# A change to a kernel

A Trainium2 kernel in raw Bass. Each change is traced through the code before it is run; then its result is given, and at the end why.

## The inputs

From the reference program:

~~~python
D_MODEL = 1024
BATCH = 1
SEQ = 256
DEPTH = 2
CTX_LEN = 256
GRID_W = 64
N_MOD = 9
D_FF = 2816
NORM_EPS = 1e-6
RWKV_HEAD = 64
D_RWKV = 3 * D_MODEL // 4
RWKV_HEADS = D_RWKV // RWKV_HEAD
DECAY_RANK = 64
ICLR_RANK = 64
GATE_RANK = 128
DECAY_SCALE = 0.606531
GN_EPS = 64e-5
D_FOURIER = D_MODEL // 4
FOURIER_GROUPS = 4
FOURIER_GROUP = D_FOURIER // FOURIER_GROUPS
D_A_IN = 3 * D_RWKV + DECAY_RANK + ICLR_RANK + GATE_RANK
D_EVEN_IN = D_A_IN + D_FOURIER
D_MIX_EVEN = D_RWKV + D_FOURIER
D_CONV = 3 * D_MODEL // 4
CONV_WIDTH = 31
POOL_WIDTHS = (2, 4, 8, 16)
D_POOL = D_MODEL // 4
POOL_GROUP = D_POOL // len(POOL_WIDTHS)
D_ODD_IN = 2 * D_CONV + D_POOL
D_MIX_ODD = D_CONV + D_POOL
DN_ALPHA = (2.0 * DEPTH) ** 0.25
DN_BETA = (8.0 * DEPTH) ** -0.25
LN_EPS = 1e-5
RG_WIDTH = D_MODEL
RG_BLOCKS = 16
RG_BLOCK = RG_WIDTH // RG_BLOCKS
CONV_W = 4
RG_C = 8.0
GLA_HEADS = 4
GLA_DK = (D_MODEL // 2) // GLA_HEADS
GLA_DV = D_MODEL // GLA_HEADS
GLA_RANK = 16
MLA_V = 128
def setup_inputs(seed=0):
    out = dict(first_inputs(seed))
    for name, value in second_inputs(seed + 1).items():
        if name != "x":
            out[name + "_2"] = value
    return out
def setup_inputs(seed=0):
    import zlib
    import numpy as np
    out = dict(_drawn_inputs(seed))
    spreads = {}
    factors = {'ctx': 3.627,
     'c_ctx': 5.616,
     'e_k_k': 6.907,
     'e_gn_w': 6.038,
     'e_gn_b': 8.0,
     'o_conv_b': 8.0,
     'o_cnorm_g': 4.989,
     'o_pool_scale': 3.985,
     'mod_b_2': 4.684,
     'conv_b_2': 8.0,
     'rg_ba_2': 31.733,
     'rg_bx_2': 8.0,
     'gla_wa2_2': 3.402,
     'gla_ba_2': 8.0,
     'gla_norm_g_2': 8.0,
     'q_norm_g_2': 8.0,
     'kv_norm_g_2': 8.0}
    for name, (base, spread) in spreads.items():
        noise = np.random.default_rng([zlib.crc32(name.encode()), seed]).standard_normal(out[name].shape)
        drawn = base * np.exp(spread * noise) if base else spread * noise
        out[name] = __import__('jax').numpy.asarray(drawn.astype(out[name].dtype))
    for name, factor in factors.items():
        out[name] = (out[name] * factor).astype(out[name].dtype)
    return out
~~~

## The kernel

This version passes the check below. Parts that the changes do not touch are left out, as marked.

~~~python
from contextlib import ExitStack
import numpy as np
import concourse.bass as bass
from concourse import mybir
ALU = mybir.AluOpType
ACT = mybir.ActivationFunctionType
AX = mybir.AxisListType
F32 = mybir.dt.float32
I32 = mybir.dt.int32
P = 128
D = 1024
DT = D // P
S = 256
# ... lines 14 to 18 left out
PRE = 4
# ... lines 20 to 23 left out
HD = 64
# ... lines 25 to 44 left out
    parts, at, n = [], {}, 0
    def add(name, a):
        nonlocal n
        full = np.zeros((P, a.shape[1]), np.float32)
        full[:a.shape[0]] = a
        parts.append(full)
        at[name] = (n, a.shape[1])
        n += a.shape[1]
# ... lines 53 to 75 left out
        both = np.concatenate([pick(u) for u in up], 1)
# ... lines 77 to 101 left out
        for of in names:
# ... lines 103 to 107 left out
        self.eng, self.sem, self.n = eng, sem, 0
# ... lines 109 to 115 left out
def build(nc, t, out, table_at, stop=None):
    stop = STOP if stop is None else stop
    with ExitStack() as ctx:
        def sb(name, shape, dt=F32):
            return ctx.enter_context(nc.sbuf_tensor(name, shape, dt))
        def sem(name):
            return ctx.enter_context(nc.semaphore(name))
# ... lines 123 to 132 left out
        SIL = sb("SIL", [P, 2, 2 * S])
        RS = sb("RS", [P, 2 * S])
# ... lines 135 to 138 left out
        PSF = ctx.enter_context(nc.psum_tensor("PS", [P, 8 * 512], F32))
        PS = [PSF[:, 512 * i:512 * (i + 1)] for i in range(8)]
# ... lines 141 to 154 left out
        def vec(name, i, n=1):
            a = VEC_AT[name] + i
            return VEC[:, a:a + n]
# ... lines 158 to 169 left out
        s_w = [sem(f"weights_loaded{i}") for i in range(2)]
        s_mm = sem("dense_tile_done")
        s_ev = sem("dense_tile_read")
# ... lines 173 to 176 left out
        s_xr = sem("x_ready")
# ... lines 178 to 182 left out
        count = {"w": 0, "t": PRE, "silu": 0}
        def ffn(gu, down, T, groups, mod, k, scale):
            tiles = 2 if T == S else 4
            sec = dict(kind="ffn", gu=gu.rearrange("(k p) n -> p k n", p=P), down=down.rearrange("(k p) n -> p k n", p=P),
                       T=T, groups=groups, w0=count["w"], t0=count["t"], silu0=count["silu"], per=tiles, mod=mod, k=k,
                       scale=scale)
# ... lines 189 to 216 left out
        def wide(c, kt, cols=2 * P):
            return wslot(c)[:, 0:kt * cols].rearrange("p (k n) -> p k n", k=kt)
# ... lines 219 to 241 left out
        YO = X[:, 1, 0:RT]
# ... lines 243 to 268 left out
        def bank(t, s, g=0):
# ... lines 270 to 345 left out
        def rwkv_ups(sp, t1):
            sp.wait_ge(s_mm, t1)
            sp.dma_start(WUP[0:HD], t["e_w_up"][0].rearrange("d r n -> r d n")).then_inc(s_mix, 16)
            sp.dma_start(WUP[HD:P], t["e_a_up"][0].rearrange("d r n -> r d n")).then_inc(s_mix, 16)
        def proj_pe(pe, mm, sec, rhs):
            idx = sec["t0"]
            for j, (src, tiles) in enumerate(sec["chunks"]):
                c = sec["w0"] + j
                pe.wait_ge(s_w[c % 2], 32 * (c // 2 + 1))
                kt, n_ = src.shape[1], src.shape[2]
                for q in tiles:
                    pe.wait_ge(s_ev, idx - 3)
                    x = rhs(idx - sec["t0"])
                    m_ = min(P, n_ - q * P)
                    for k in range(kt):
                        last = mm(PS[idx % 4][0:m_, 0:S], wide(c, kt, n_)[:, k, q * P:q * P + m_], x(k),
                                  start=(k == 0), stop=(k == kt - 1))
                    last.then_inc(s_mm, 1)
                    idx += 1
# ... lines 365 to 489 left out
        def rwkv_pe(pe, mm, ph):
# ... lines 491 to 515 left out
            for r in range(3):
                if r:
                    pe.wait_ge(s_pa if r == 1 else s_post, 1)
                for g in range(3):
                    pe.wait_ge(s_ev, idx - 3)
                    src = YO if r == 0 else PT1
# ... lines 522 to 545 left out
            pe.wait_ge(s_ev, m["pc"]["t0"])
            proj_pe(pe, mm, m["pc"], lambda i: lambda k: ZO[:, k])
        def rwkv_scan_act(act, A, seq):
# ... lines 549 to 574 left out
            for n in range(n0, n0 + CH):
# ... lines 576 to 594 left out
                for t in range(NT):
                    act.wait_ge(s_pp[t], e_pe.after(n, "KBT"))
                    A(part(KHT, t), flat(t, 1, 0), ACT.Copy)
                    A(part(BHT, t), flat(t, 1, 1), ACT.Copy, scale=-1.0).then_inc(s_va[t], 1)
                for t in range(NT):
                    act.wait_ge(s_pp[t], e_pe.after(n, "VT"))
                    A(part(VT1, t), flat(t, 1, 0), ACT.Copy)
                    vt = flat(t, 1, 0).rearrange("p (q f e) -> p q f e", q=TQ, f=2)
                    for f in range(2):
                        for g in range(2):
                            ins = A(cols4(VT0)[half(g), qs(t), f], vt[half(f), :, g], ACT.Copy)
# ... lines 606 to 618 left out
        def rwkv_act(act, A, link, ph):
            m = mixers["rwkv"]
            nsh = 0
            for seq in range(2):
                sec = m["pa" if seq == 0 else "pb"]
                n_tiles = sec["t1"] - sec["t0"]
                for i in range(n_tiles):
                    idx = sec["t0"] + i
                    act.wait_ge(s_mm, idx + 1)
                    if seq == 1 and i >= 20:
                        A(U_[:, i - 20], PS[idx % 4][:, 0:S], ACT.Copy).then_inc(s_ev, 1)
# ... lines 630 to 632 left out
                    A(ZP[:, nsh % 2, 1:S + 1], PS[idx % 4][:, 0:S], ACT.Copy).then_inc(s_ev, 1)
# ... lines 634 to 636 left out
                for d in range(2):
                    for q in range(RT):
# ... lines 639 to 642 left out
                        A(SG[:, i % 2], PS[idx % 4][:, 0:S], ACT.Sigmoid, bias=vec("e_w0", RT * d + q))\
                            .then_inc(s_ev, 1)
                        act.wait_ge(s_mm, idx + 2)
                        A(KA[d][:, q], PS[(idx + 1) % 4][:, 0:S], ACT.Sigmoid, bias=vec("e_a0", RT * d + q))\
# ... lines 647 to 661 left out
            for g in range(3):
                act.wait_ge(s_mm, idx + 1)
                ins = A(PT2[:, 2 * g:2 * g + 2], PS[idx % 4][:, :].rearrange("p (a b) -> p a b", a=2), ACT.Sqrt,
                        bias=eps["gn"], scale=1.0 / HD)
                ins.then_inc(s_ev, 1)
                idx += 1
            A(GD, GD, ACT.Sigmoid).then_inc(s_pa, 1)
            idx = m["post"] + 12
            for tt in range(2):
                act.wait_ge(s_mm, idx + 1)
                A(F1[:, tt], PS[idx % 4][:, :].rearrange("p (a b) -> p a b", a=2), ACT.Copy).then_inc(s_ev, 1)
                idx += 1
        def rwkv_scan_dve(dve, V, seq):
            lat = seq == 1
            eye = tab("eye64")
            def mask(name):
                return tab(name).rearrange("p (d e) -> p d e", d=2).unsqueeze(1).to_broadcast([P, TQ, 2, HD])
            def out(dst, t, s):
                return V.tensor_copy(cols4(dst)[:, qs(t)], outs(t, s))
            def out_and_eye(dst, t, s):
                return V.tensor_tensor(cols4(dst)[:, qs(t)], outs(t, s),
                                       eye.unsqueeze(1).unsqueeze(1).to_broadcast([P, TQ, 2, HD]), ALU.add)
# ... lines 684 to 700 left out
            for n in range(n0, n0 + CH):
                more = n + 1 < n0 + CH
                for t in range(NT):
# ... lines 704 to 706 left out
                    V.tensor_tensor(cols4(N2I)[:, qs(t)], cols4(N2)[:, qs(t)],
                                    eye.unsqueeze(1).unsqueeze(1).to_broadcast([P, TQ, 2, HD]), ALU.add)\
# ... lines 709 to 747 left out
                for t in range(NT):
# ... lines 749 to 754 left out
                    V.tensor_tensor(cols4(MST)[:, qs(t)], cols4(MST)[:, qs(t)],
                                    WC[:, n % 2, qs(t)].unsqueeze(3).to_broadcast([P, TQ, 2, HD]), ALU.mult)\
# ... lines 757 to 763 left out
        def rwkv_scan_pool(pool, seq):
            lat = seq == 1
            G = nc.gpsimd
            def chunk(n, d):
                c = n % CH if d == 0 else CH - 1 - n % CH
                return slice(c * HD, (c + 1) * HD)
# ... lines 770 to 785 left out
            def with_eye(t, n):
                pool.wait_ge(s_vf[t], e_masked.after(n, "MD"))
                G.tensor_tensor(cols4(IMD)[:, qs(t)], cols4(MD)[:, qs(t)],
                                tab("eye64").unsqueeze(1).unsqueeze(1).to_broadcast([P, TQ, 2, HD]), ALU.add)\
# ... lines 790 to 796 left out
            for n in range(n0, n0 + CH):
# ... lines 798 to 803 left out
                for name, of, to in (("ETR", ETR, ETI), ("ET2", ET2, ET2I)):
                    for t in range(NT):
                        pool.wait_ge(s_vd[t], e_dve.after(n, name))
                        G.tensor_tensor(cols4(to)[:, qs(t)], cols4(of)[:, qs(t)],
                                        tab("eye64").unsqueeze(1).unsqueeze(1).to_broadcast([P, TQ, 2, HD]), ALU.add)\
# ... lines 809 to 816 left out
        def rwkv_dve(dve, V, link, ph):
            m = mixers["rwkv"]
            DS = 0.606531
            link(V.tensor_scalar(MU[:, 0], vec("e_mu", 0, 20), -1.0, 1.0, ALU.mult, ALU.add))
            link(V.tensor_scalar(MU[:, 1], vec("e_mu", 0, 20), 0.5, None, ALU.mult))
            link(V.tensor_scalar(OKA[:, :], vec("e_k_a", 0, RT), -1.0, 1.0, ALU.mult, ALU.add))
# ... lines 823 to 828 left out
            for seq in range(2):
                sec = m["pa" if seq == 0 else "pb"]
                kinds = list(range(6, 19)) if seq == 0 else list(range(20))
                for i, f in enumerate(kinds):
                    idx = sec["t0"] + i
# ... lines 834 to 843 left out
                for d in range(2):
                    for q in range(RT):
# ... lines 846 to 851 left out
                        else:
                            link(V.tensor_scalar(P65[:, :, 1:HD + 1], ts4, -DS, None, ALU.mult))
                            V.tensor_tensor(Q_[1][:, q], P65[:, :, HD:HD + 1].to_broadcast([P, 4, HD + 1]), P65,
# ... lines 855 to 858 left out
                for d in range(2):
                    for q in range(RT):
                        ins = V.tensor_scalar(KD[d][:, q], KA[d][:, q], vec("e_k_a", q), OKA[:, q:q + 1], ALU.mult,
# ... lines 862 to 864 left out
                for q in range(RT):
                    ins = V.tensor_scalar(K_[:, q], K_[:, q], vec("e_k_k", q), None, ALU.mult)
# ... lines 867 to 893 left out
            for q in range(RT):
                ins = V.tensor_scalar(YO[:, q], YO[:, q], vec("e_gn_w", q), vec("e_gn_b", q), ALU.mult, ALU.add)
# ... lines 896 to 898 left out
            for q in range(RT):
                ins = V.tensor_scalar(PT1[:, q], PT1[:, q], vec("e_r_k", q), None, ALU.mult)
# ... lines 901 to 903 left out
                dve.wait_ge(s_mm, idx + 1)
                pv = PS[idx % 4][:, :].rearrange("p (a b) -> p a b", a=2)
                V.tensor_tensor(PT2[:, 2 * g:2 * g + 2], V_[:, 2 * g:2 * g + 2], pv, ALU.mult).then_inc(s_ev, 1)
                idx += 1
            dve.wait_ge(s_ev, idx)
            link(V.tensor_tensor(YO, YO, PT2, ALU.add))
            for g in range(3):
                dve.wait_ge(s_mm, idx + 1)
                pv = PS[idx % 4][:, :].rearrange("p (a b) -> p a b", a=2)
                V.tensor_tensor(ZO[:, 2 * g:2 * g + 2], YO[:, 2 * g:2 * g + 2], pv, ALU.mult).then_inc(s_ev, 1)
                idx += 1
            idx += 2
            dve.wait_ge(s_mm, idx + 1)
            V.tensor_copy(ZO[:, 6:8], PS[idx % 4][:, :].rearrange("p (a b) -> p a b", a=2)).then_inc(s_ev, 1)
            idx += 1
            dve.wait_ge(s_ev, idx)
            proj_add(dve, V, m["pc"])
        def proj_add(dve, V, sec):
            for i in range(DT):
                idx = sec["t0"] + i
                dve.wait_ge(s_mm, idx + 1)
                V.scalar_tensor_tensor(X[:, 0, i], PS[idx % 4][:, 0:S], HG[:, 0, i:i + 1], X[:, 0, i], ALU.mult,
                                       ALU.add).then_inc(s_ev, 1)
            dve.wait_ge(s_ev, sec["t1"])
        CW, CT_ = 31, 6
        UP = region(0, [CT_, S + CW - 1])
        CO = region(1716, [CT_, S])
        ZC = region(3328, [DT, S])
        PQ = region(5376, [2, S])
        POOLW = region(5888, [2, HD])
# ... lines 934 to 945 stand in the diff
            def cols(a):
# ... lines 947 to 955 stand in the diff
            def first(sp):
                sp.wait_ge(s_ev, m["pin"]["t0"])
                for g in range(4):
                    sp.dma_start(POOLW[(g % 2) * HD:(g % 2 + 1) * HD, g // 2], t["o_pool_w"][0, g]).then_inc(s_cw, 16)
                a, n_ = table_at["pool"]
                sp.dma_start(POOLM.rearrange("p a b c -> p (a b c)"), t["table"][:, a:a + n_]).then_inc(s_cw, 16)
            m["pin"]["first"] = first
            m["phases"] = conv_phases
# ... lines 964 to 1083 stand in the diff
        XAP = region(4096, [DT, S + 3])
        TH = region(4096, [DT, S])
        ST = region(4096, [4, 3, S])
        XC = region(6168, [DT, S])
        AR_ = region(8216, [DT, S])
        AI = region(10264, [DT, S])
        QG = region(12312, [4, S])
        KG = region(13336, [4, S])
        LA = region(14360, [4, S])
        YH = Y[:, :, S:2 * S]
        VTOK = X[:, 1].rearrange("p a b -> p (a b)").rearrange("p (t n) -> p t n", t=2)
        AF = ADAW[:, :, :, :].rearrange("p a b c -> p (a b c)")
        def spare(first, *shape):
            a = AF[:, first:first + int(np.prod(shape))]
            names = "abcd"[:len(shape)]
            return a.rearrange(f"p ({' '.join(names)}) -> p {' '.join(names)}", **dict(zip(names, shape)))
        RGW = spare(0, 2, DT, HD)
        WA2 = spare(1024, 512)
        QD, KI, KE = spare(1536, 4, S), spare(2560, 4, S), spare(3584, 4, S)
        KET = spare(4608, 2, 512)
        ZA = spare(5632, S)
        BC, DX = spare(6144, 4, S), spare(7168, 4, S)
        SCO = spare(7168, 4, 4, HD)
        RR = region(12312, [4, S])
        SPL = sb("SPL", [P, 5, DT])
        DEC = sb("DEC", [P, 4, 4])
        s_gw = sem("gla_weights_loaded")
        s_ga = sem("gla_scalar_step")
        def gla_plan():
            w = t["even_w_in_2"][0].rearrange("(k p) n -> p k n", p=P)
            def cols(a, n_=2 * P):
# ... lines 1115 to 1118 left out
            m["la"] = count["t"]
            m["rg"] = m["la"] + 4
            count["t"] = m["rg"] + 16
            m["pv"] = proj([(cols(3072 + 256 * j), pair) for j in range(4)])
            m["p2"] = proj([(cols(4096 + 256 * j), pair) for j in range(4)] + [(cols(1024 + 256 * j), pair) for j in range(4)])
            m["sc"] = count["t"]
            m["sq"] = m["sc"] + 1 + 2 + 8 + 8
            count["t"] = m["sq"] + 2
            wo = t["even_w_out_2"][0].rearrange("(k p) n -> p k n", p=P)
            m["pout"] = proj([(wo[:, :, 256 * j:256 * (j + 1)], pair) for j in range(4)])
            m["t1"] = count["t"]
            def first(sp):
                sp.wait_ge(s_acc, len(ADA_GROUPS))
                for g, name in enumerate(("rg_wa_2", "rg_wx_2")):
                    src = t[name][0].rearrange("(f b) i j -> b i f j", b=2)
                    for b in range(2):
                        sp.dma_start(RGW[b * HD:(b + 1) * HD, g], src[b]).then_inc(s_gw, 16)
# ... lines 1136 to 1139 left out
        def gla_phases(layer):
            m = mixers["gla"]
            n_y = n["y"]
            n_sp, n_xc, n_sp2, n_l, n_den, n_th, n_ls, n_be, n_qk = [bump("x") for _ in range(9)]
            n_pack, n_o = bump("x"), bump("x")
            e_done, ln_done, squared = 1, 2, 14
            def pe(pe, mm):
                pe.wait_ge(s_y, n_y)
                proj_pe(pe, mm, m["p1"], lambda i: lambda k: Y[:, k, 0:S])
# ... lines 1149 to 1156 left out
                pe.wait_ge(s_xr, n_xc)
                for f in range(DT):
                    for g in range(2):
                        pe.wait_ge(s_ev, idx - 3)
                        for b in range(2):
                            h = slice(b * HD, (b + 1) * HD)
# ... lines 1163 to 1166 left out
                idx = sec["t0"]
                for j in range(4):
                    c = sec["w0"] + j
                    pe.wait_ge(s_w[c % 2], 32 * (c // 2 + 1))
                    for tt in range(2):
                        pe.wait_ge(s_ev, idx - 3)
                        for k in range(DT):
                            last = mm(PS[idx % 4][:, 0:S], Y[:, k, tt * P:(tt + 1) * P], wide(c, DT)[:, k, :],
# ... lines 1175 to 1177 left out
                proj_pe(pe, mm, m["p2"], lambda i: lambda k: Y[:, k, 0:S])
                idx = m["sc"]
                pe.wait_ge(s_ev, idx)
                pe.wait_ge(s_xr, n_qk)
                for h in range(4):
                    for c in range(4):
                        tok = slice(c * HD, (c + 1) * HD)
# ... lines 1185 to 1189 left out
                for tt in range(2):
                    for h in range(4):
                        last = nc.tensor.transpose(PS[idx % 4][:, h * P:(h + 1) * P], KE[:, h, tt * P:(tt + 1) * P],
# ... lines 1193 to 1196 left out
                for h in range(4):
                    for par in range(2):
                        pe.wait_ge(s_ev, idx - 3)
                        r = slice(par * HD, (par + 1) * HD)
                        for tt in range(2 - par):
                            last = mm(PS[idx % 4][:, tt * S:(tt + 1) * S], KET[r, tt, h * P:(h + 1) * P],
                                      VTOK[r, tt, h * S:(h + 1) * S], start=True, stop=True)
# ... lines 1204 to 1206 left out
                for h in range(4):
                    for q in range(2):
                        pe.wait_ge(s_ev, idx - 3)
                        v = slice(h * S + q * P, h * S + (q + 1) * P)
# ... lines 1211 to 1228 left out
                pe.wait_ge(s_xr, n_o)
                proj_pe(pe, mm, m["pout"], lambda i: lambda k: Z16[:, k])
            def act(act, A, link):
                act.wait_ge(s_xr, n_sp)
                A(SPL[:, 1], SPL[:, 0], ACT.Exp, scale=-1.0).then_inc(s_ga, 1)
                act.wait_ge(s_ga, e_done)
                A(SPL[:, 2], SPL[:, 1], ACT.Ln, bias=eps["one"]).then_inc(s_ga, 1)
                idx = m["p1"]["t0"]
                for i in range(17):
                    act.wait_ge(s_mm, idx + 1)
                    b = PS[idx % 4][:, 0:S]
                    if i < 8:
                        A(XAP[:, i, 3:S + 3], b, ACT.Copy).then_inc(s_ev, 1)
                    elif i == 8:
                        A(ZA[0:16], b[0:16], ACT.Copy).then_inc(s_ev, 1)
                    elif i < 13:
                        A(QG[:, i - 9], b, ACT.Copy, scale=P ** -0.5).then_inc(s_ev, 1)
                    else:
                        A(KG[:, i - 13], b, ACT.Copy).then_inc(s_ev, 1)
                    idx += 1
                for h in range(4):
                    act.wait_ge(s_mm, idx + 1)
                    A(LA[:, h], PS[idx % 4][:, 0:S], ACT.Identity, bias=vec("gla_ba_2", h)).then_inc(s_ev, 1)
                    idx += 1
                for f in range(DT):
                    for g, (dst, name) in enumerate(((AR_, "rg_ba_2"), (AI, "rg_bx_2"))):
                        act.wait_ge(s_mm, idx + 1)
                        A(dst[:, f], PS[idx % 4][:, 0:S], ACT.Sigmoid, bias=vec(name, f)).then_inc(s_ev, 1)
                        idx += 1
                for i in range(24):
                    act.wait_ge(s_mm, idx + 1)
                    b = PS[idx % 4][:, 0:S]
                    if i < 8:
                        j, tt = i // 2, i % 2
                        A(VTOK[:, tt, j * S:(j + 1) * S], b, ACT.Copy).then_inc(s_ev, 1)
                    elif i < 16:
                        A(Z16[:, i], b, ACT.Silu).then_inc(s_ev, 1)
# ... lines 1266 to 1268 left out
                    if i == 0:
# ... lines 1270 to 1272 left out
                        A(DX, DX, ACT.Exp, scale=-1.0).then_inc(s_ga, 1)
                        act.wait_ge(s_ga, 4)
                        A(DX, DX, ACT.Ln, bias=eps["one"]).then_inc(s_ga, 1)
                    elif i == 2:
                        act.wait_ge(s_xr, n_l)
                        A(TH, AR_, ACT.Tanh, scale=-1.0).then_inc(s_ga, 1)
                        act.wait_ge(s_ga, 6)
                        A(AR_, AR_, ACT.Exp).then_inc(s_ga, 1)
                    elif i == 6:
                        act.wait_ge(s_xr, n_th)
                        A(TH, TH, ACT.Sqrt).then_inc(s_ga, 1)
                    elif i == 7:
                        act.wait_ge(s_xr, n_be)
                        A(QD, BC, ACT.Exp)
                        A(KI, BC, ACT.Exp, scale=-1.0)
# ... lines 1288 to 1290 left out
                act.wait_ge(s_ev, m["sq"])
                A(AI, AR_, ACT.Square).then_inc(s_ga, squared - 10)
                idx = m["sq"]
                for g in range(2):
                    act.wait_ge(s_mm, idx + 1)
                    A(RR[:, 2 * g:2 * g + 2], PS[idx % 4][:, :].rearrange("p (a b) -> p a b", a=2), ACT.Sqrt,
                      bias=eps["rms2"], scale=1.0 / S).then_inc(s_ev, 1)
                    idx += 1
            def dve(dve, V, link):
                def say(ins, k):
                    ins.then_inc(s_xr, 1)
                    dve.wait_ge(s_xr, k)
                lam = vec("rg_lam_2", 0, DT)
# ... lines 1304 to 1314 left out
                dve.wait_ge(s_ev, m["p1"]["t0"] + 8)
                for f in range(DT):
                    ins = V.tensor_scalar(XC[:, f], XAP[:, f, 0:S], vec("conv_w_2", f), vec("conv_b_2", f), ALU.mult,
                                          ALU.add)
                for k in range(1, 4):
                    link(ins)
                    for f in range(DT):
                        ins = V.scalar_tensor_tensor(XC[:, f], XAP[:, f, k:k + S], vec("conv_w_2", DT * k + f), XC[:, f],
# ... lines 1323 to 1340 left out
                for h in range(4):
                    bc = BC[:, h].rearrange("p (c e) -> p c e", c=4)
                    ins = V.tensor_tensor(DX[:, h].rearrange("p (c e) -> p c e", c=4),
                                          bc[:, :, HD - 1:HD].to_broadcast([P, 4, HD]), bc, ALU.subtract)
# ... lines 1345 to 1360 left out
                sv = SCO.rearrange("p h (c two) e -> p h c two e", two=2)
                for par in range(2):
                    r = slice(par * HD, (par + 1) * HD)
                    for h in range(4):
                        ins = V.scalar_tensor_tensor(sv[r, h, :, par], pv[r, h], 3.0e38,
                                                     tab("incl")[r, 0:HD].unsqueeze(1).to_broadcast([HD, 2, HD]), ALU.min,
# ... lines 1367 to 1369 left out
                for tt in range(2):
                    dve.wait_ge(s_mm, idx + 1)
                    V.tensor_copy(KET[:, tt], PS[idx % 4][:, :]).then_inc(s_ev, 1)
# ... lines 1373 to 1386 left out
                dve.wait_ge(s_ev, m["sq"] + 2)
# ... lines 1388 to 1392 left out
                for i in range(DT):
                    ins = V.scalar_tensor_tensor(Z16[:, 8 + i], AR_[:, i], vec("gla_norm_g_2", i % 2), Z16[:, 8 + i],
                                                 ALU.mult, ALU.mult)
                say(ins, n_o)
                proj_add(dve, V, m["pout"])
# ... lines 1398 to 1422 left out
        def mla_plan():
            w = t["odd_w_in_2"][0].rearrange("(k p) n -> p k n", p=P)
            m = dict(p1=proj([(w[:, :, 0:256], [0, 1]), (w[:, :, 256:448], [0, 1])]))
            m["nrm"] = count["t"]
            count["t"] += 2
            m["up"] = proj([(t["w_q_up_2"][0].rearrange("(k p) n -> p k n", p=P), list(range(16))),
                            (t["w_kv_up_2"][0].rearrange("(k p) n -> p k n", p=P), list(range(12)))])
            m["rot"] = count["t"]
            m["att"] = m["rot"] + 5
            count["t"] = m["att"] + 3 * NH
            wo = t["odd_w_out_2"][0].rearrange("(k p) n -> p k n", p=P)
            m["pout"] = proj([(wo[:, :, 256 * j:256 * (j + 1)], [0, 1]) for j in range(4)])
            m["t1"] = count["t"]
            def first(sp):
                sp.dma_start(POSI[:, :], t["positions_2"][0:1, :].to_broadcast([HD, S])).then_inc(s_pos, 16)
# ... lines 1438 to 1440 left out
        def mla_phases(layer):
            m = mixers["mla"]
            n_y = n["y"]
            n_ang, n_lat, n_rope = [bump("x") for _ in range(3)]
            def pe(pe, mm):
# ... lines 1446 to 1455 left out
                pe.wait_ge(s_xr, n_lat)
                sec = m["up"]
                c = sec["w0"]
                pe.wait_ge(s_w[c % 2], 32 * (c // 2 + 1))
# ... lines 1460 to 1471 left out
                pe.wait_ge(s_w[c % 2], 32 * (c // 2 + 1))
# ... lines 1473 to 1492 left out
                pe.wait_ge(s_xr, n_rope)
# ... lines 1494 to 1524 left out
                pe.wait_ge(s_ev, m["pout"]["t0"])
                proj_pe(pe, mm, m["pout"], lambda i: lambda k: ZM[:, k])
            def act(act, A, link):
                idx = m["p1"]["t0"]
                for i in range(4):
                    act.wait_ge(s_mm, idx + 1)
                    if i < 3:
                        A(CQ[:, i], PS[idx % 4][:, 0:S], ACT.Copy).then_inc(s_ev, 1)
                    else:
                        A(KP[0:HD], PS[idx % 4][0:HD, 0:S], ACT.Copy).then_inc(s_ev, 1)
# ... lines 1535 to 1542 left out
                for i in range(16):
                    act.wait_ge(s_mm, idx + 1)
                    if i < 8:
                        A(QN[:, i], PS[idx % 4][:, 0:S], ACT.Copy, scale=192 ** -0.5).then_inc(s_ev, 1)
                    else:
                        A(QP[0:HD, i - 8], PS[idx % 4][0:HD, 0:S], ACT.Copy, scale=192 ** -0.5).then_inc(s_ev, 1)
                    idx += 1
                for i in range(12):
                    act.wait_ge(s_mm, idx + 1)
                    if i < 8:
                        A(KN[:, i], PS[idx % 4][:, 0:S], ACT.Copy).then_inc(s_ev, 1)
# ... lines 1554 to 1558 left out
                act.wait_ge(s_xr, n_ang)
# ... lines 1560 to 1568 left out
            def dve(dve, V, link):
                def say(ins, k):
                    ins.then_inc(s_xr, 1)
                    dve.wait_ge(s_xr, k)
# ... lines 1573 to 1585 left out
                dve.wait_ge(s_ev, m["up"]["t0"])
# ... lines 1587 to 1593 left out
                for g in range(4):
                    dve.wait_ge(s_mm, idx + 1)
                    V.tensor_tensor(QR[h64, 2 * g:2 * g + 2], PS[idx % 4][h64, :].rearrange("p (a b) -> p a b", a=2),
                                    SIN[h64].unsqueeze(1).to_broadcast([HD, 2, S]), ALU.mult).then_inc(s_ev, 1)
# ... lines 1598 to 1653 left out
        for sec in F:
# ... lines 1655 to 1659 left out
        def add(kind, *args):
            phases.append((kind, *args))
        def bump(name):
            n[name] += PIECES if name == "y" else 1
            return n[name]
        def sum_squares(T, scale, e, centred=False):
# ... lines 1666 to 1685 left out
        def deepnorm(at, then):
            add("xsum", [x_waits(k + 1) for k in range(DT)], n["rs"], bump("ns"))
# ... lines 1688 to 1735 left out
        def _(sp):
# ... lines 1737 to 1743 left out
            def load_gu(sec, j, u):
                c = sec["w0"] + u
                for g in range(2):
                    sp.dma_start(gate_up(c)[:, g], sec["gu"][:, :, bass.ds(j * (2 * P) + g * FF, 2 * P)])\
                      .then_inc(s_w[c % 2], 16)
            def load_down(sec, j, u):
                c = sec["w0"] + PAIRS + u
                for g in range(2):
                    ks = slice(g * PAIRS, (g + 1) * PAIRS)
                    sp.dma_start(wide(c, FT)[:, ks], sec["down"][:, ks, bass.ds(j * (2 * P), 2 * P)])\
                      .then_inc(s_w[c % 2], 16)
            for sec in plan:
# ... lines 1756 to 1771 left out
                else:
                    if "first" in sec:
                        sec["first"](sp)
                    for j, (src, tiles) in enumerate(sec["chunks"]):
# ... lines 1776 to 1781 left out
                        for ks, cs in halves:
                            sp.dma_start(wide(c, kt, n)[:, ks, cs], src[:, ks, cs]).then_inc(s_w[c % 2], 16)
                    if "then" in sec:
                        sec["then"](sp)
            for i in range(PIECES):
                ks = slice(DT // PIECES * i, DT // PIECES * (i + 1))
                sp.wait_ge(s_xr, n_final - PIECES + 1 + i)
# ... lines 1789 to 1791 left out
        def _(pool):
            for g, (layer, tile) in enumerate(ADA_GROUPS):
                if g == 0:
                    pool.wait_ge(s_mm, PRE)
                if g == F[1]["group0"]:
# ... lines 1797 to 1802 left out
                    for i, name in enumerate(("c", "c_2")):
                        pool.dma_start(CB[:, i], t[name].to_broadcast([P, D])).then_inc(s_c2, 16)
# ... lines 1805 to 1809 left out
        def _(pe):
# ... lines 1811 to 1823 left out
            def ffn(sec, n_y):
                T, w0, t0, per = sec["T"], sec["w0"], sec["t0"], sec["per"]
                def unit(u, dyn):
                    c = w0 + u
                    n_w = 32 * (c // 2 + 1)
                    pe.wait_ge(s_w[c % 2], n_w if dyn is None else dyn * 16 + n_w)
# ... lines 1830 to 1847 left out
                pe.wait_ge(s_ev, t0 + per * PAIRS)
                td = t0 + per * PAIRS
                with steps(pe, 0, 4, 2) as j:
                    for u in range(2):
                        c = w0 + PAIRS + u
                        pe.wait_ge(s_w[c % 2], j * 16 + 32 * (c // 2 + 1))
# ... lines 1854 to 1895 left out
        def _(act):
            A = nc.scalar.activation
            link = Chain(act, s_act)
            def ffn(sec):
                T, t0, per, k0 = sec["T"], sec["t0"], sec["per"], sec["silu0"]
                def gate(f, u, dyn):
# ... lines 1902 to 1909 left out
                    A(SIL[:, u % 2, 0:T], PS[bank % 4][:, 0:T], ACT.Silu).then_inc(s_silu, 1)
# ... lines 1911 to 1915 left out
            def squares(src, dst, n_wait, kt=DT):
# ... lines 1917 to 1921 left out
            def root(T, scale, e, n, n_y, n_x):
# ... lines 1923 to 1925 left out
                if n_x:
                    act.wait_ge(s_xr, n_x)
                A(RS[:, 0:T], NORM_PS[:, 0:T], ACT.Sqrt, bias=eps[e], scale=scale).then_inc(s_rs, 1)
            act.dma_start(VEC[:, :], t["vectors"]).then_inc(s_vec, 16)
            act.dma_start(CT[:], t["table"][:, 0:ncols]).then_inc(s_tab, 16)
            for i, name in enumerate(("c", "c_ctx")):
                act.dma_start(CB[:, i], t[name].to_broadcast([P, D])).then_inc(s_cb, 16)
            act.wait_ge(s_vec, 16)
            A(SC[:, 0, :], vec("c", 0, DT), ACT.Silu)
            A(SC[:, 1, :], vec("c_ctx", 0, DT), ACT.Silu).then_inc(s_sc, 1)
            act.wait_ge(s_tab, 16)
            first = True
            for ph in phases:
                if ph[0] == "ffn":
                    if ph[1] == 1:
                        act.wait_ge(s_c2, 32)
                        A(CB[:, :], CB[:, :], ACT.Silu).then_inc(s_sc, 1)
# ... lines 1943 to 1945 left out
                elif ph[0] == "root":
                    root(*ph[1:])
                    if first:
                        act.wait_ge(s_cb, 32)
                        A(CB[:, :], CB[:, :], ACT.Silu).then_inc(s_sc, 1)
# ... lines 1951 to 1957 left out
        def _(dve):
# ... lines 1959 to 1997 left out
            def ffn(sec):
                T, t0, per, k0 = sec["T"], sec["t0"], sec["per"], sec["silu0"]
# ... lines 2000 to 2008 left out
                for u in range(PAIRS):
                    n_ = sec["groups"][u]
                    for q in range(2):
# ... lines 2012 to 2018 left out
                        V.tensor_tensor(H[:, f, 0:T], SIL[:, q, 0:T], up, ALU.mult).then_inc(s_ev, per // 2)
# ... lines 2020 to 2032 left out
                dve.wait_ge(s_ev, sec["t1"])
# ... lines 2034 to 2067 left out
            def scaled(n_rs, g, n_x):
# ... lines 2069 to 2073 left out
                ins.then_inc(s_xr, 1)
                dve.wait_ge(s_xr, n_x)
# ... lines 2076 to 2087 left out
            def center(n_ns, n_x):
# ... lines 2089 to 2091 left out
                for i in range(PIECES):
                    x = X[:, 0, kt * i:kt * (i + 1)]
                    V.tensor_tensor(x, x, RS[:, 0:S].unsqueeze(1).to_broadcast([P, kt, S]),
                                    ALU.subtract).then_inc(s_xr, 1)
                dve.wait_ge(s_xr, n_x)
            def layer_norm(n_rs, at, n_x, then, n_y):
# ... lines 2098 to 2102 left out
                for i in range(0, DT, kt):
# ... lines 2104 to 2108 left out
                    if not then:
                        ins.then_inc(s_xr, 1)
                    elif i + kt < DT:
                        link(ins)
                    else:
                        ins.then_inc(s_xr, 1)
                        dve.wait_ge(s_xr, n_x)
# ... lines 2116 to 2148 left out
    both = np.stack([np.asarray(inputs[name]).reshape(S, DT, P) for name in ("x", "ctx")])
# ... lines 2150 to 2164 left out
~~~

## The check

Each version is built for the chip and then run in the instruction-level simulator with its race detector on. The run must end, and the outputs must be finite and agree with the reference within bounds. A version can fail by a data race, a semaphore race, a deadlock, NaN or inf, wrong values, a read of memory that it has not written, or a refusal by the build. The simulator fills memory that was never written with NaN and refuses most reads of bytes that still belong to an earlier tile. The race detector takes semaphore waits and drains, with what follows from them, as order. Queue order serves between TensorE's matmuls and transposes, except in the row-tile case below; on another engine it does not order a compute instruction's write after an earlier compute instruction's read, whatever the distance. It also counts as data races, when nothing orders them, two engines on one PSUM bank and 32-partition quadrant, reads included; two matmuls from different row tiles of one tiling mode into one bank and quadrant; and two Pool instructions in which different Q7 cores both read or both write the same 16 partitions, the cores being counted from each operand's start partition. A wait on an engine's compute instruction covers its earlier compute instructions. Most reads of SBUF or PSUM bytes last written under another tensor's name are refused, padding included.

## Change 1, to the kernel above

~~~diff
--- before.py
+++ after.py
@@ -934,12 +934,19 @@
         QM = region(6016, [2, S])
         POOLM = region(6528, [4, 2, S])
         SQC = region(8704, [CT_, S])
-        VTAPS = 16
+        VTAPS = 20
+        PAD = CW // 2
+        CBANK = (0, 1, 2, 3, 4, 6)
         PTAPS = CW - VTAPS
         DIAG = region(10240, [3, PTAPS, P])
         s_dg = sem("tap_diagonals_ready")
         s_cw = sem("pool_tables_loaded")
-        s_sg = sem("gate_sigmoid_ready")
+        s_cu = sem("conv_input_ready")
+        s_tp = sem("taps_added")
+        s_cp = sem("tap_products_done")
+        s_ca = sem("taps_complete")
+        s_cq = sem("pool_product_done")
+        s_cr = sem("conv_normed")
         s_cz = sem("conv_branch_ready")
         def conv_plan():
             w = t["o_w_in"][0].rearrange("(k p) n -> p k n", p=P)
@@ -947,9 +954,6 @@
                 return w[:, :, a:a + 2 * P]
             m = dict(pin=proj([(cols(c), [0, 1]) for j in range(3) for c in (256 * j, 768 + 256 * j)]
                               + [(cols(1536), [0, 1])]))
-            m["cv"] = count["t"]
-            m["mid"] = m["cv"] + CT_
-            count["t"] = m["mid"] + 4 + 4
             wo = t["o_w_out"][0].rearrange("(k p) n -> p k n", p=P)
             m["pout"] = proj([(wo[:, :, 256 * j:256 * (j + 1)], [0, 1]) for j in range(4)])
             m["t1"] = count["t"]
@@ -964,120 +968,125 @@
             return m
         def conv_phases(layer):
             m = mixers["conv"]
-            sec, mid = m["pin"], m["mid"]
+            sec = m["pin"]
             n_y = n["y"]
             def pe1(pe, mm):
                 pe.wait_ge(s_y, n_y)
                 proj_pe(pe, mm, sec, lambda i: lambda k: Y[:, k, 0:S])
-                idx = m["cv"]
-                pe.wait_ge(s_ev, idx)
+                pe.wait_ge(s_ev, sec["t1"])
+                pe.wait_ge(s_cw, 80)
+                for tt in range(2):
+                    for g in range(4):
+                        h = slice((g % 2) * HD, (g % 2 + 1) * HD)
+                        last = mm(PS[7][:, tt * S + g * HD:tt * S + (g + 1) * HD], PQ[h, g // 2, tt * P:(tt + 1) * P],
+                                  POOLW[h, g // 2], start=True, stop=True)
+                last.then_inc(s_cq, 1)
                 for f in range(CT_):
                     pe.wait_ge(s_dg, f + 1)
-                    if f >= 4:
-                        pe.wait_ge(s_ev, idx - 3)
+                    pe.wait_ge(s_cu, f + 1)
                     for k in range(PTAPS):
-                        last = mm(PS[idx % 4][:, 0:S], DIAG[:, f % 3, k], UP[:, f, VTAPS + k:VTAPS + k + S],
+                        last = mm(PS[CBANK[f]][:, 0:S], DIAG[:, f % 3, k], UP[:, f, VTAPS + k:VTAPS + k + S],
                                   start=(k == 0), stop=(k == PTAPS - 1))
-                    last.then_inc(s_mm, 1)
-                    idx += 1
+                    last.then_inc(s_cp, 1)
+                    if f == 0:
+                        pe.wait_ge(s_cz, 1)
+                        for g in range(4):
+                            h = slice((g % 2) * HD, (g % 2 + 1) * HD)
+                            for tt in range(2):
+                                last = mm(PS[5][h, (g // 2) * S:(g // 2 + 1) * S], QM[:, tt, g * HD:(g + 1) * HD],
+                                          POOLM[:, g, tt], start=(tt == 0), stop=(tt == 1))
+                        last.then_inc(s_cq, 1)
+                pe.wait_ge(s_cz, 2)
             def act1(act, A, link):
                 def diagonals(f):
                     if f >= 3:
-                        act.wait_ge(s_mm, m["cv"] + f - 2)
+                        act.wait_ge(s_cp, f - 2)
                     for k in range(PTAPS):
                         last = A(DIAG[:, f % 3, k], ident, ACT.Copy, scale=vec("o_conv_w", CT_ * (VTAPS + k) + f))
                     last.then_inc(s_dg, 1)
                 act.wait_ge(s_ev, sec["t0"])
                 for f in range(3):
                     diagonals(f)
-                for f in range(CT_):
-                    idx = sec["t0"] + 4 * (f // 2) + 2 + f % 2
-                    act.wait_ge(s_mm, idx + 1)
-                    if f >= 2:
-                        act.wait_ge(s_ev, idx - (5, 3)[f % 2])
-                    A(SIL[:, f % 2, 0:S], PS[idx % 4][:, 0:S], ACT.Sigmoid).then_inc(s_sg, 1)
-                for f in range(3, CT_):
+                for i in range(14):
+                    act.wait_ge(s_mm, sec["t0"] + i + 1)
+                    f = 2 * (i // 4) + i % 2
+                    ps = PS[(sec["t0"] + i) % 4][:, 0:S]
+                    if i >= 12:
+                        ins = A(PQ[:, i - 12], ps, ACT.Copy)
+                    elif i % 4 < 2:
+                        ins = A(UP[:, f, PAD:PAD + S], ps, ACT.Copy)
+                    else:
+                        ins = A(CO[:, f], ps, ACT.Sigmoid)
+                    ins.then_inc(s_ev, 1)
+                act.wait_ge(s_cq, 1)
+                A(QM.rearrange("p t n -> p (t n)"), PS[7][:, :], ACT.Copy).then_inc(s_cz, 1)
+                diagonals(3)
+                act.wait_ge(s_cq, 2)
+                for g in range(2):
+                    ins = A(ZC[:, 6 + g], PS[5][:, g * S:(g + 1) * S], ACT.Copy, scale=vec("o_pool_scale", g))
+                ins.then_inc(s_cz, 1)
+                for f in range(4, CT_):
                     diagonals(f)
             def dve1(dve, V, link):
-                link(V.memset(UP, 0.0))
+                V.memset(UP[:, :, 0:PAD], 0.0)
+                link(V.memset(UP[:, :, PAD + S:S + 2 * PAD], 0.0))
+                n_tp = 0
+                for j in range(CT_ // 2):
+                    dve.wait_ge(s_ev, sec["t0"] + 4 * j + 4)
+                    for f in (2 * j, 2 * j + 1):
+                        u = UP[:, f, PAD:PAD + S]
+                        V.tensor_tensor(u, u, CO[:, f], ALU.mult).then_inc(s_cu, 1)
+                    for k in range(VTAPS):
+                        for f in (2 * j, 2 * j + 1):
+                            u, w = UP[:, f, k:k + S], vec("o_conv_w", CT_ * k + f)
+                            if k == 0:
+                                dve.wait_ge(s_cu, f + 1)
+                                ins = V.tensor_scalar(CO[:, f], u, w, vec("o_conv_b", f), ALU.mult, ALU.add)
+                            else:
+                                dve.wait_ge(s_tp, n_tp - 1)
+                                ins = V.scalar_tensor_tensor(CO[:, f], u, w, CO[:, f], ALU.mult, ALU.add)
+                            ins.then_inc(s_tp, 1)
+                            n_tp += 1
                 for f in range(CT_):
-                    idx = sec["t0"] + 4 * (f // 2) + f % 2
-                    dve.wait_ge(s_mm, idx + 1)
-                    dve.wait_ge(s_sg, f + 1)
-                    V.tensor_tensor(UP[:, f, CW // 2:CW // 2 + S], SIL[:, f % 2, 0:S], PS[idx % 4][:, 0:S], ALU.mult)\
-                        .then_inc(s_ev, 1 if f % 2 == 0 else 3)
-                for q in range(2):
-                    idx = sec["t0"] + 12 + q
-                    dve.wait_ge(s_mm, idx + 1)
-                    V.tensor_copy(PQ[:, q], PS[idx % 4][:, 0:S]).then_inc(s_ev, 1)
-                dve.wait_ge(s_ev, sec["t1"])
-                for f in range(CT_):
-                    ins = V.tensor_scalar(CO[:, f], UP[:, f, 0:S], vec("o_conv_w", f), vec("o_conv_b", f), ALU.mult,
-                                          ALU.add)
-                for k in range(1, VTAPS):
-                    link(ins)
-                    for f in range(CT_):
-                        ins = V.scalar_tensor_tensor(CO[:, f], UP[:, f, k:k + S], vec("o_conv_w", CT_ * k + f), CO[:, f],
-                                                     ALU.mult, ALU.add)
-                link(ins)
-                for f in range(CT_):
-                    dve.wait_ge(s_mm, m["cv"] + f + 1)
-                    V.tensor_tensor(CO[:, f], CO[:, f], PS[(m["cv"] + f) % 4][:, 0:S], ALU.add).then_inc(s_ev, 1)
-                dve.wait_ge(s_ev, m["mid"])
+                    dve.wait_ge(s_cp, f + 1)
+                    dve.wait_ge(s_tp, n_tp)
+                    V.tensor_tensor(CO[:, f], CO[:, f], PS[CBANK[f]][:, 0:S], ALU.add).then_inc(s_ca, 1)
+                dve.wait_ge(s_ca, CT_)
             add("do", pe1, act1, dve1)
-            add("squares", [CO], [SQC], [(s_ev, mid)])
-            add("sum", S, SQC, CT_, [bump("sq")], n["rs"])
+            for i in range(3):
+                two = slice(2 * i, 2 * i + 2)
+                add("squares", [CO[:, two]], [SQC[:, two]], [(s_ca, 2 * i + 2)])
+            add("sum", S, SQC, CT_, [bump("sq") for i in range(3)], n["rs"])
             add("root", S, 1.0 / 768, "rms", bump("ns"), n["y"], n["x"])
             n_rs = bump("rs")
-            n_u = bump("x")
             def pe2(pe, mm):
-                idx = mid
-                pe.wait_ge(s_cw, 80)
-                pe.wait_ge(s_ev, mid)
-                for tt in range(2):
-                    for par in range(2):
-                        pe.wait_ge(s_ev, idx - 3)
-                        h = slice(par * HD, (par + 1) * HD)
-                        for g2 in range(2):
-                            last = mm(PS[idx % 4][:, g2 * HD:(g2 + 1) * HD], PQ[h, g2, tt * P:(tt + 1) * P],
-                                      POOLW[h, g2], start=True, stop=True)
+                out = m["pout"]
+                idx = out["t0"]
+                for j, (src, tiles) in enumerate(out["chunks"]):
+                    c = out["w0"] + j
+                    pe.wait_ge(s_w[c % 2], 32 * (c // 2 + 1))
+                    for q in tiles:
+                        if idx - out["t0"] >= 4:
+                            pe.wait_ge(s_ev, idx - 3)
+                        for i, k in enumerate((6, 7, 0, 1, 2, 3, 4, 5)):
+                            if idx == out["t0"] and i >= 2 and i % 2 == 0:
+                                pe.wait_ge(s_cz, 2 + i // 2)
+                            last = mm(PS[idx % 4][:, 0:S], wide(c, DT)[:, k, q * P:(q + 1) * P], ZC[:, k],
+                                      start=(i == 0), stop=(i == DT - 1))
                         last.then_inc(s_mm, 1)
                         idx += 1
-                pe.wait_ge(s_ev, idx)
-                for g in range(4):
-                    pe.wait_ge(s_ev, idx - 3)
-                    h = slice((g % 2) * HD, (g % 2 + 1) * HD)
-                    for tt in range(2):
-                        last = mm(PS[idx % 4][h, 0:S], QM[:, tt, g * HD:(g + 1) * HD], POOLM[:, g, tt],
-                                  start=(tt == 0), stop=(tt == 1))
-                    last.then_inc(s_mm, 1)
-                    idx += 1
-                pe.wait_ge(s_ev, idx)
-                pe.wait_ge(s_cz, 1)
-                proj_pe(pe, mm, m["pout"], lambda i: lambda k: ZC[:, k])
             def act2(act, A, link):
-                act.wait_ge(s_xr, n_u)
-                for f in range(CT_):
-                    last = A(ZC[:, f], CO[:, f], ACT.Silu, scale=vec("o_cnorm_g", f))
-                last.then_inc(s_cz, 1)
+                for i in range(3):
+                    act.wait_ge(s_cr, i + 1)
+                    for f in (2 * i, 2 * i + 1):
+                        last = A(ZC[:, f], CO[:, f], ACT.Silu, scale=vec("o_cnorm_g", f))
+                    last.then_inc(s_cz, 1)
             def dve2(dve, V, link):
                 dve.wait_ge(s_rs, n_rs)
                 link(V.reciprocal(RS[:, 0:S], RS[:, 0:S]))
-                V.tensor_tensor(CO, CO, RS[:, 0:S].unsqueeze(1).to_broadcast([P, CT_, S]), ALU.mult).then_inc(s_xr, 1)
-                idx = mid
-                for tt in range(2):
-                    for par in range(2):
-                        dve.wait_ge(s_mm, idx + 1)
-                        q = QM[:, tt].rearrange("p (g two c) -> p g two c", g=2, two=2)
-                        V.tensor_copy(q[:, :, par], PS[idx % 4][:, 0:P].rearrange("p (g c) -> p g c", g=2))\
-                            .then_inc(s_ev, 1)
-                        idx += 1
-                for g in range(4):
-                    h = slice((g % 2) * HD, (g % 2 + 1) * HD)
-                    dve.wait_ge(s_mm, idx + 1)
-                    V.tensor_scalar(ZC[h, 6 + g // 2], PS[idx % 4][h, 0:S], vec("o_pool_scale", g // 2)[h], None,
-                                    ALU.mult).then_inc(s_ev, 1)
-                    idx += 1
+                for i in range(3):
+                    co = CO[:, 2 * i:2 * i + 2]
+                    V.tensor_tensor(co, co, RS[:, 0:S].unsqueeze(1).to_broadcast([P, 2, S]), ALU.mult).then_inc(s_cr, 1)
                 proj_add(dve, V, m["pout"])
             add("do", pe2, act2, dve2)
         Z16 = region(0, [16, S])
~~~

### Trace

1. The hunks, in order.
 - Constants: `VTAPS` 16 to 20, so `PTAPS = 11`; `PAD = 15`; `CBANK`. `s_sg` goes; `s_cu, s_tp, s_cp, s_ca, s_cq, s_cr` come; `DIAG` shrinks to [3, 11, P].
 - `conv_plan`: the `cv` and `mid` tile counts go, so `pout` follows `pin`.
 - `pe1`: pool products into bank 7, conv taps into `CBANK`, pool-matrix products into bank 5.
 - `act1`: reads all 14 pin tiles, copies QM, writes ZC[6:8].
 - `dve1`: memsets of the pads, gating, taps, final add.
 - `squares` in three pieces, `sum` with three waits.
 - `pe2`, `act2`, `dve2`: pout with reordered k, `s_cr`, `s_cz`.

2. Counts on `s_ev`. `pin` has 7 chunks of 2 tiles, 14 tiles; `act1` increments once per tile, 14 in all. `proj` sets t1 = t0 + 14 on the passing evidence that `sec["t1"]` was waited on after 14 increments (1+3 per pair over three pairs, 12, plus 2). `pout` then starts at t0 + 14. `count["t"]` and `s_mm` advance alike, because `cv` and `mid` no longer increment either. Totals stay consistent.

3. Pin order. Chunks run c = 0, 768, 256, 1024, 512, 1280, 1536. Tile i: `i % 4 < 2` is the value half with f = 2*(i//4) + i%2; i % 4 of 2 or 3 is the gate half of the same f. Old code read value at 4*(f//2)+f%2 and sigmoid at +2. These agree. The bank `(t0+i)%4` matches `proj_pe`. Sigmoid goes to CO[:, f], and `dve1` multiplies UP by CO after `s_ev >= t0+4j+4`. That increment comes from ACT alone, in order, so it covers the four tiles.

4. Could UP's memset race with ACT's copy? The memset covers columns 0:15 and 271:286; ACT writes 15:271, disjoint, and UP has S+30 = 286 columns. Bytes are covered entirely. PE reads UP pads after `s_cu >= f+1`, whose increment is on a DVE instruction after the memset; a wait covers earlier ones, and `link` waits besides.

5. Do earlier users of the region still hold UP, CO, DIAG, PQ? Previously UP's memset was DVE, first write by DVE without a wait on anything; now ACT writes UP after `s_mm >= t0+1`. PE reaches that after `s_y >= n_y` from DVE, and DVE's earlier section ended by `dve.wait_ge(s_ev, sec["t1"])`. CO formerly was first written by DVE after `s_ev` t1; now by ACT after `s_mm` t0+3, ordered behind Y from DVE. DIAG was already written by ACT after `s_ev >= t0`. PE's previous reads of the region (H) were complete before its later matmuls signalled `s_mm`. Closed on these lines.

6. DVE taps by hand. The j = 0 gates increment `s_cu` to 1 and 2. k = 0, f = 0 waits `s_cu >= 1`; writes CO[0] while its own gate product read CO[0]: finished, since `s_cu >= 1` fires on completion. For f = 1, `s_cu >= 2`. At k = 1, f = 0: n_tp = 2, wait `s_tp >= 1`, meaning the k = 0, f = 0 step is done. At k = 1, f = 1: n_tp = 3, wait 2. Alternation gives distance two, so each CO[f] read waits for its previous write. Last of j = 0: n_tp reaches 40. j = 1, k = 0 waits only `s_cu >= 3, 4`; k = 1 f = 2: n_tp = 42, wait 41. The end is 120, and the final add waits 120. Taps use UP columns k to k+S, 19+256 = 275 < 286; pads stand ready from `link`.

7. Does the DVE read of UP for k = 0 need both? UP[f] is gated before; wait `s_cu >= f+1` covers it. Vector `s_cu` increments come from DVE only; `s_tp` from DVE only; `s_cp` from PE only; no mixed increments.

8. PE banks. `PS[7]` at the start: who used it? Banks 4 to 7 are not dense tiles, whose index is `% 4`; `NORM_PS` lies among them, its bank in left-out lines. `CBANK` = 0,1,2,3,4,6 skips 5 and 7, and both of those carry pool products. If NORM_PS is bank 4 or 5, prior readers were ACT `root` and this phase's Y depended on that root; if ADA uses banks, those are left out too. The later `sum` writes NORM_PS after `s_sq`, which follows `s_ca`, when DVE's reads are done up to f. With the first piece at `s_ca >= 2`, `sum` may write NORM_PS while DVE still reads bank 4 (f = 4) or 6 (f = 5). That is a conflict only if NORM_PS is bank 4 or 6. However `dve1` ends with `dve.wait_ge(s_ca, CT_)`, which orders DVE, not PE or ACT. The deliberate skipping of 5 leaves NORM_PS at 5 or 7 likely; the line defining it is left out.

9. PQ product. Row groups: `h` is partitions 0:64 for even g, 64:128 for odd, so lhsT and rhs start at row 0 or 64 with K = 64. These are two row tiles, and all eight matmuls of 128 output partitions write bank 7.
 - tt = 0, g = 0: rows 0:64, columns 0:64 of bank 7.
 - tt = 0, g = 1: rows 64:128, columns 64:128 of the same bank 7, and nothing between them.
 The old `pe2` loops put `par` outside `g2`, with a separate bank `PS[idx % 4]` for each `par`, so row tiles never shared a bank; both `par` of one tt went to consecutive idx.

10. Is anything between them an order? `last.then_inc(s_cq, 1)` follows the whole loop; no PE wait stands inside it. The Trainium skill's PSUM page says different row tiles cannot access the same bank at once and that software must synchronise them; two such writes from different row tiles were measured to raise the collision error. The check counts exactly this as a race, and queue order does not serve across row tiles. The quadrants coincide, since each output spans all 128 partitions.

11. Bank 5. QM lhsT has K = 128, so one row tile; `h` on the output picks column tiles 0 or 64, disjoint quadrants. `start=True` for g = 2 clears bits of bank 5 in quadrants 0-1, but g = 0's group is complete by then. Its data stay. POOLM needs `s_cw`, waited at 80 earlier. This place is clean.

12. Remaining places. `s_cz`: QM gives 1, ZC pool half 2, then 3, 4, 5; `pe2` at i = 2, 4, 6 waits 3, 4, 5. ACT order fits: `diagonals(3)` waits `s_cp >= 1`, which PE signals before waiting `s_cz >= 1`; that was already given earlier, so no cycle. `diagonals(4)` waits `s_cp >= 2`, reached with `s_dg >= 2`. `pout` tiles reuse banks 0 to 3 after `s_cz >= 3`, which follows the root and `s_ca` of all. The first tile's k = 6 matmul writes bank t0 % 4 before that, but the `sum` phase on PE awaited three squares, the last at `s_ca >= 6`.

13. The weighing: in step 9 adjacent matmuls of row tiles 0 and 64 write bank 7 on all quadrants with no wait, on every schedule. No other step yields an earlier stop; the unknown NORM_PS bank is secondary. The forecast is a PSUM bank race in the pool products of `pe1`.

Verdict before the run: it fails with a data race (chance of passing: 5 in 100).

### Result

The version failed with a data race.

~~~text
PsumBankConflict: PSUM bank conflict (core 0): PE WRITE(PS) and the earlier PE WRITE(PS) both use PSUM bank 7, partitions 0-31, and nothing orders them: the earlier instruction is PE instruction #6946 and engine PE is only synchronized with PE instructions through #6945. PSUM collision: two Tensor Engine matmuls from different row tiles (stationary operands at SBUF partitions 0 and 64, tiling mode 64x128) write the same PSUM bank quadrant (partitions 0-127 and 0-127) without ordering. The PE array runs different row tiles of one tiling mode concurrently; on trn2 this is NRT error 1004 (PSUM_COLLISION) at 4 or more fp32 columns per matmul and silently wrong sums at 1-2 columns.
Prior Instruction I-8009 :  PE Matmult wait:S[pool_tables_loaded]>=80 out=[dt.float32@PS_set+3584:[[4096, 128], [1, 64]]] in=[dt.float32@ARENA_set+5888:[[16384, 64], [1, 64]], dt.float32@ARENA_set+5376:[[16384, 64], [1, 128]]] start_tensor_calc=True stop_tensor_calc=True tile_size=(64, 128) tile_position=(0, 0) 
Current Instruction I-8010 :  PE Matmult out=[dt.float32@PS_set+3648:[[4096, 128], [1, 64]]] in=[dt.float32@ARENA_set+1054464:[[16384, 64], [1, 64]], dt.float32@ARENA_set+1053952:[[16384, 64], [1, 128]]] start_tensor_calc=True stop_tensor_calc=True tile_size=(64, 128) tile_position=(64, 0) 
~~~

## Trying a fix

Steps 9 and 10 of the trace already found this. The message's #6945 and #6946 are g = 0 and g = 1 of tt = 0: `PS_set+3584` and `PS_set+3648` are columns 0 and 64 of bank 7, with operands at partitions 0 and 64. Each row tile needs its own bank; bank 3 is free after `s_ev` reaches `sec["t1"]` and is next written after `s_cz >= 1`.

~~~diff
--- before.py
+++ after.py
@@ -979,6 +979,6 @@
                     for g in range(4):
                         h = slice((g % 2) * HD, (g % 2 + 1) * HD)
-                        last = mm(PS[7][:, tt * S + g * HD:tt * S + (g + 1) * HD], PQ[h, g // 2, tt * P:(tt + 1) * P],
-                                  POOLW[h, g // 2], start=True, stop=True)
+                        last = mm(PS[(7, 3)[g % 2]][:, tt * S + g * HD:tt * S + (g + 1) * HD],
+                                  PQ[h, g // 2, tt * P:(tt + 1) * P], POOLW[h, g // 2], start=True, stop=True)
                 last.then_inc(s_cq, 1)
                 for f in range(CT_):
@@ -1020,5 +1020,9 @@
                     ins.then_inc(s_ev, 1)
                 act.wait_ge(s_cq, 1)
-                A(QM.rearrange("p t n -> p (t n)"), PS[7][:, :], ACT.Copy).then_inc(s_cz, 1)
+                qm = QM.rearrange("p t n -> p (t n)").rearrange("p (q two c) -> p q two c", q=4, two=2)
+                for par in range(2):
+                    pv = PS[(7, 3)[par]][:, :].rearrange("p (q two c) -> p q two c", q=4, two=2)
+                    ins = A(qm[:, :, par], pv[:, :, par], ACT.Copy)
+                ins.then_inc(s_cz, 1)
                 diagonals(3)
                 act.wait_ge(s_cq, 2)
~~~

Row tile 0 now writes only bank 7 and row tile 64 only bank 3. The two ACT copies take the written 64-column blocks, and the increment of `s_cz` on the second covers both, so the conv taps of f = 3 enter bank 3 after them. No count moves. The bank 5 products use all 128 rows. The remaining risk is a second fault: the bank of `NORM_PS` and the left-out code behind the three `squares` pieces are not printed. Chance of passing: 83 in 100.

The patched version passed the check.

The run confirms the cure: each row tile has its own bank, and no wait is added. The try's "Each row tile needs its own bank" is too strict: a semaphore wait at each change of row tile within bank 7 would order the writes too. It was not run on a chip. The taps, the early `QM` and `VTAPS` stay; the products of odd g move to bank 3, and the single ACT copy becomes two. The cause's "#6945 and #6946 are g = 0 and g = 1" is false: #6946 is g = 0, and #6945 is merely the last instruction synchronized. The printed bank 5 products need no mending.

## Why change 1 failed

The deciding rule is in the check's text and in the Trainium skill's PSUM page: queue order does not serve between TensorE writes from different row tiles of one tiling mode to one bank and quadrant, whichever columns they use. The replaced `pe2` loop gave each `par` its own `PS[idx % 4]`, which protected these products. The fault is real on a chip too: the PSUM page measures error 1004 at 4 or more fp32 columns, and each product has 64.

The trace in hindsight. The forecast was right, and by the real cause; steps 9 and 10 decided it. Step 8's "skipping of 5 leaves NORM_PS at 5 or 7 likely", like its placing of NORM_PS among banks 4 to 7, is a guess: the definition is left out, and the change's own use of `PS[5]` and `PS[7]` is another reason for the skip. The pass of the patched version shows that its banks were accepted, not where NORM_PS lies. Step 5 rests partly on left-out lines about earlier users of the region. Step 2's 14 tiles, step 6's 40 and 120, and step 12's `s_cz` values recount correctly.

To carry over. When matmuls from different row tiles of one tiling mode are gathered into one PSUM bank, check every such pair, not only neighbours, for a shared quadrant with no wait that orders the two: disjoint columns and TensorE queue order do not separate row tiles.
